# A change to a kernel

A Trainium2 kernel in raw Bass. Each change is traced through the code before it is run; then its result is given, and at the end why.

## The inputs

From the reference program:

~~~python
D_MODEL = 1024
BATCH = 1
SEQ = 1024
DEPTH = 1
DEC_BATCH = 8
DEC_SEQ = 4
PAST_LEN = 8192
PAGE_SIZE = 128
PLE_DIM = 256
GDN_WIDTH = D_MODEL // 2
GDN_HEAD_DIM = 128
GDN_HEADS = GDN_WIDTH // GDN_HEAD_DIM
GDN_QKV_DIM = 3 * GDN_WIDTH
GDN_CONV = 4
GDN_CHUNK = 64
SC_WIDTH = D_MODEL - GDN_WIDTH
SC_CONV = 3
D_FF = 4 * D_MODEL
EPS = 1e-6
OFF_QKV = 0
OFF_A = OFF_QKV + GDN_QKV_DIM
OFF_B = OFF_A + GDN_HEADS
OFF_Z = OFF_B + GDN_HEADS
OFF_SC_B = OFF_Z + GDN_WIDTH
OFF_SC_C = OFF_SC_B + SC_WIDTH
OFF_SC_H = OFF_SC_C + SC_WIDTH
IN_DIM = OFF_SC_H + SC_WIDTH
kernel_name = "hymba_gdn_shortconv_decode_step"
_drawn_inputs = setup_inputs
def setup_inputs(seed: int = 0) -> dict:
    key = jax.random.key(seed)
    ks = jax.random.split(key, 24)
    f32 = jnp.float32
    nrm = lambda k_, shape, scale: jax.random.normal(k_, shape, f32) * scale
    gain = lambda k_, shape: 1.0 + 0.02 * jax.random.normal(k_, shape, f32)
    a_init = jax.random.uniform(ks[10], (DEPTH, GDN_HEADS), f32, 1.0, 16.0)
    dt = jnp.exp(jax.random.uniform(ks[11], (DEPTH, GDN_HEADS), f32, np.log(1e-3), np.log(1e-1)))
    return {
        "x_prompt": nrm(ks[0], (BATCH, SEQ, D_MODEL), 1.0),
        "x_sample": nrm(ks[1], (DEC_BATCH, DEC_SEQ, D_MODEL), 1.0),
        "state_gdn_conv": nrm(ks[2], (DEPTH, DEC_BATCH, GDN_CONV - 1, GDN_QKV_DIM), 1.0),
        "state_gdn": nrm(ks[3], (DEPTH, DEC_BATCH, GDN_HEADS, GDN_HEAD_DIM, GDN_HEAD_DIM), 0.3),
        "state_sc_conv": nrm(ks[4], (DEPTH, DEC_BATCH, SC_CONV - 1, SC_WIDTH), 1.0),
        "p_prompt": nrm(ks[5], (DEPTH, BATCH, SEQ, PLE_DIM), 1.0),
        "p_sample": nrm(ks[6], (DEPTH, DEC_BATCH, DEC_SEQ, PLE_DIM), 1.0),
        "norm_mix": gain(ks[7], (DEPTH, D_MODEL)),
        "w_in": nrm(ks[8], (DEPTH, D_MODEL, IN_DIM), D_MODEL ** -0.5),
        "w_conv_qkv": nrm(ks[9], (DEPTH, GDN_CONV, GDN_QKV_DIM), GDN_CONV ** -0.5),
        "a_log": jnp.log(a_init),
        "dt_bias": dt + jnp.log(-jnp.expm1(-dt)),
        "w_gdn_norm": gain(ks[12], (DEPTH, GDN_HEAD_DIM)),
        "w_conv_sc": nrm(ks[13], (DEPTH, SC_CONV, SC_WIDTH), SC_CONV ** -0.5),
        "w_out": nrm(ks[14], (DEPTH, D_MODEL, D_MODEL), D_MODEL ** -0.5),
        "norm_mlp": gain(ks[15], (DEPTH, D_MODEL)),
        "w_up": nrm(ks[16], (DEPTH, D_MODEL, D_FF), D_MODEL ** -0.5),
        "w_down": nrm(ks[17], (DEPTH, D_FF, D_MODEL), D_FF ** -0.5),
        "norm_ple": gain(ks[18], (DEPTH, D_MODEL)),
        "w_ple_gate": nrm(ks[19], (DEPTH, D_MODEL, D_MODEL), D_MODEL ** -0.5),
        "w_ple_proj": nrm(ks[20], (DEPTH, PLE_DIM, D_MODEL), PLE_DIM ** -0.5),
        "norm_f": gain(ks[21], (D_MODEL,)),
    }
def setup_inputs(seed=0):
    import zlib
    import numpy as np
    out = dict(_drawn_inputs(seed))
    spreads = {}
    factors = {'w_gdn_norm': 8.0, 'norm_mlp': 3.749, 'norm_ple': 8.0, 'norm_f': 2.747}
    for name, (base, spread) in spreads.items():
        noise = np.random.default_rng([zlib.crc32(name.encode()), seed]).standard_normal(out[name].shape)
        drawn = base * np.exp(spread * noise) if base else spread * noise
        out[name] = jnp.asarray(drawn.astype(out[name].dtype))
    for name, factor in factors.items():
        out[name] = (out[name] * factor).astype(out[name].dtype)
    return out
~~~

## The kernel

This version passes the check below. Parts that the changes do not touch are left out, as marked.

~~~python
import concourse.bass as bass
from concourse import mybir
from contextlib import ExitStack
P = 128
D = 1024
KD = D // P
TP = 1024
NB = 8
NT = 4
TS = NB * NT
T = TP + TS
TH = T // 3
NTT = TP // P
H = 4
GW = H * P
QKV = 3 * GW
NQ = QKV // P
SCW = D - GW
NSC = SCW // P
CW = 4
SW = 3
PAD = CW - 1
SEG = PAD + NT
PRE = PAD + TP + NB * SEG
CV = PRE - PAD
FF = 4 * D
FC = 4
NFC = FF // P // FC
PLE = 256
KP = PLE // P
EPS = 1e-6
OFF_A = QKV
OFF_Z = OFF_A + 2 * H
OFF_SB = OFF_Z + GW
OFF_SC = OFF_SB + SCW
OFF_SH = OFF_SC + SCW
QSCALE = float(P) ** -0.5
LEVELS = 7
NPAR = NTT + 1
STEPS = (["begin0", "prep_norm0", "prep_kk0", "prep_norm1", "prep_kk1", "prep_x0", "prep_x1"]
         + [f"{w}{x}_{l}" for l in range(1, LEVELS) for w, x in (("y", 0), ("y", 1), ("z", 0), ("z", 1))]
         + [f"{s}{x}" for x in range(2) for s in ("s_in", "s_solve", "s_out", "s_norm")])
BODY_MM = 4 * KD * 9
FILL = {"begin0": 50, "prep_norm0": 38, "prep_norm1": 38, "prep_kk0": 16, "prep_kk1": 18, "prep_x0": 4, "prep_x1": 2,
# ... lines 45 to 49 left out
def fill_range(step):
    at = sum(FILL[s] for s in STEPS[:STEPS.index(step)])
    return at, at + FILL[step]
def thirds_after(step):
    a, b = fill_range(step)
    return [t for t in range(12) if a < 24 * (t + 1) <= b]
# ... lines 56 to 81 left out
        self.evacuated = sem("evacuated")
# ... lines 83 to 159 left out
        self.sq_made = sem("sq_made")
        self.ssq_added = sem("ssq_added")
# ... lines 162 to 173 left out
        self.p_lo_made = sem("p_lo_made")
        self.gate_made = sem("gate_made")
        self.x_scaled = sem("x_scaled")
        self.rt_mm = sem("rt_mm")
        self.rt_root = sem("rt_root")
        self.rt_ready = sem("rt_ready")
        self.y_turned = sem("y_turned")
        self.y_act = sem("y_act")
        self.y_dve = sem("y_dve")
def trunk(nc, x_p, x_s, st_qkv, st_gdn, st_sc, p_p, p_s, norm_mix, w_in, w_cq, a_log, dt_bias, w_gn, w_cs,
# ... lines 184 to 186 left out
    ALU, ACT = mybir.AluOpType, mybir.ActivationFunctionType
    MUL, ADD, SUB, MAX, MIN = ALU.mult, ALU.add, ALU.subtract, ALU.max, ALU.min
    ds = bass.ds
    z_dram = nc.dram_tensor("z_spill", (H, P, T), f32, kind="Internal").ap()
    y_dram = nc.dram_tensor("ysc_spill", (NSC * P, T), f32, kind="Internal").ap()
# ... lines 192 to 198 left out
    with ctx:
        def sb(name, shape, dt=f32, scope=ctx):
            return scope.enter_context(nc.sbuf_tensor(name, shape, dt))
        def sem(name):
            return ctx.enter_context(nc.semaphore(name))
# ... lines 204 to 208 left out
        ident = sb("ident", [P, P])
        ones = sb("ones", [P, P])
# ... lines 211 to 214 left out
        n_fin = sb("n_fin", [P, KD])
        eps = sb("eps", [P, 1])
        gnw = sb("gnw", [P, 1])
        r_tok = sb("r_tok", [P, NPAR])
# ... lines 219 to 250 left out
        S = sb("S", [P, H, P], scope=mixer)
        Tb = [sb(f"Tb{i}", [P, H, P], scope=mixer) for i in range(5)]
        kn = [sb(f"kn{x}", [P, H, P], scope=mixer) for x in range(2)]
        AT = [sb(f"AT{x}", [P, H, P], scope=mixer) for x in range(2)]
        PT = [sb(f"PT{x}", [P, H, P], scope=mixer) for x in range(2)]
        qg = [sb(f"qg{x}", [P, H, P], scope=mixer) for x in range(2)]
        X = [sb(f"X{x}", [P, H, P], scope=mixer) for x in range(2)]
        XT = [sb(f"XT{x}", [P, H, P], scope=mixer) for x in range(2)]
# ... lines 259 to 268 left out
        xres = sb("xres", [P, KD, T], scope=tail)
        ssq = sb("ssq", [P, T], scope=tail)
        tm = [sb(f"tm{i}", [P, TH], scope=tail) for i in range(2)]
        sq = [sb(f"sq{i}", [P, TH], scope=tail) for i in range(2)]
# ... lines 273 to 278 left out
        p_hi = sb("p_hi", [P, KP, T], f32r, scope=ple)
        p_lo = sb("p_lo", [P, KP, T], f32r, scope=ple)
        p_tok = [sb(f"p_tok{t}", [P, PLE], scope=ple) for t in range(NTT + 1)]
        gate = sb("gate", [P, H, T], scope=ple)
        y_tok = [sb(f"y_tok{i}", [P, D], scope=ple) for i in range(3)]
        ple.close()
        pg = [ctx.enter_context(nc.psum_tensor(f"pg{i}", [P, 512], f32)) for i in range(3)]
        bk = [ctx.enter_context(nc.psum_tensor(f"bk{i}", [P, 512], f32)) for i in range(5)]
# ... lines 287 to 289 left out
        y_sent = [sem(f"y_sent{i}") for i in range(3)]
        sm = Signals(sem)
        def at(base, p=0, step=1):
            return base if isinstance(p, int) and p == 0 else p * step + base
        def twelfths(b, p, q):
            return at(12 * b + q, p, 24)
        def cols(n):
            return slice(n * TH, (n + 1) * TH)
        def tokens(t):
            return P if t < NTT else TS
        def heads(ap):
            return ap.rearrange("p (h t) -> p h t", h=H)
        def spread(ap, n):
            return ap[:, :, None].to_broadcast([ap.shape[0], ap.shape[1], n])
        def samples(ap):
            return ap[:, PAD + TP:PRE].rearrange("p (b s) -> p b s", s=SEG)
        def sample_cv(ap):
            return samples(ap)[:, :, 0:NT]
        def flat(ap):
            return ap[:, :, :].rearrange("p h t -> p (h t)")
        SMALL = H * TS
        def hsmall(ap):
            return ap.rearrange("p (h t) -> p h t", h=H)
        U_QKV, U_B, U_OUT = 1, 1 + NQ, 1 + NQ + 16
        U_MLP = U_OUT + KD
        U_PLE = U_MLP + 8 * NFC
        N_UNITS = U_PLE + 10
        def up_unit(c):
            return U_MLP if c == 0 else U_MLP + 4 + 8 * (c - 1)
        def down_unit(c):
            return U_MLP + 8 * (c + 1) if c < NFC - 1 else U_MLP + 8 * NFC - 4
        MLP_ORDER = [("up", 0)]
        for _c in range(NFC):
            if _c + 1 < NFC:
                MLP_ORDER.append(("up", _c + 1))
            MLP_ORDER.append(("down", _c))
        WIDE = 2 * P
        CHAIN_ABS, CHAIN_LOG_A, CHAIN_G = 3, 20, 23
        PARAMS = 16 * (6 + CW + SW)
        ZEROED = 5
        STATES_OUT = 16 * (1 + 6 + 2)
        MASKS = 1
        block = ctx.enter_context(nc.Block())
        @block.sync
        def _(sp):
            def load_w(b, p, src, kt):
                if b >= 2 or not isinstance(p, int):
                    sp.wait_ge(sm.w_lo_made, at(b - 1, p, 2))
                dst = w_raw[b % 2][:, :, :].rearrange("p (k d) m -> p k (d m)", k=kt)
                sp.dma_start(dst, src).then_inc(raw_in[b % 2], 16)
            for t in range(NTT + 1):
                src = x_p[0, t * P:(t + 1) * P, :] if t < NTT else x_s.rearrange("b t d -> (b t) d")
                sp.dma_start(x_tok[t][0:tokens(t), :], src).then_inc(x_loaded[t], 16)
                if t == 0:
                    sp.dma_start(n_mix[:, :], norm_mix[0].rearrange("(k p) -> p k", p=P),
# ... lines 345 to 350 left out
            def load(dst, src):
                sp.dma_start(dst, src, allow_slow_non_contiguous=True).then_inc(sm.params_in, 16)
# ... lines 353 to 407 left out
            def load_xcol(x, i):
                f = ds(i * WIDE + x * P, P)
                sp.dma_start(x_col[x][:, 0:NTT, :], x_p[0].rearrange("(t p) d -> p t d", p=P)[:, :, f]) \
                    .then_inc(xcol_in[x], 16)
                sp.dma_start(x_col[x][0:TS, NTT, :], x_s.rearrange("b t d -> (b t) d")[:, f]) \
                    .then_inc(xcol_in[x], 16)
# ... lines 414 to 458 left out
        def _(pe):
            mm, turn = nc.tensor.matmul, nc.tensor.transpose
            def group(b, p, q, s, bank, terms):
                if 12 * b + q - 2 * s > 0:
                    pe.wait_ge(sm.evacuated, twelfths(b, p, q - 2 * s))
                for i, (w, a) in enumerate(terms):
                    last = mm(pg[bank][:, 0:TH], w, a, start=i == 0, stop=i == len(terms) - 1)
                last.then_inc(sm.mm_done, s)
            def panel_ready(b, p):
                pe.wait_ge(sm.w_lo_made, at(b + 1, p, 2))
            def parts(slot, kt, d, hi, lo, n):
                wh = w_hi[slot][:, :, :].rearrange("p (k d) m -> p k d m", k=kt)
                wl = w_lo[slot][:, :, :].rearrange("p (k d) m -> p k d m", k=kt)
                out = []
                for k in range(kt):
                    out += [(wh[:, k, d, :], hi[:, k, cols(n)]), (wh[:, k, d, :], lo[:, k, cols(n)]),
                            (wl[:, k, d, :], hi[:, k, cols(n)])]
                return out
            def unit(b, p, kt, hi, lo, ready=None, banks_out=None, then=None):
                panel_ready(b, p)
                per = KD // kt
                for d in range(per):
                    for n in range(3):
                        if ready is not None and d == 0:
                            pe.wait_ge(*ready(n))
                        if banks_out is not None and d == 0:
                            pe.wait_ge(sm.evacuated, banks_out[n])
                        s = 4 // per
                        group(b, p, (3 * d + n) * s, s, n, parts(b % 2, kt, d, hi, lo, n))
                        if then is not None and d == 0 and n == 1:
                            then()
# ... lines 490 to 556 left out
                def per_head(f):
                    for h in range(H):
                        last = f(h, slice(h * P, (h + 1) * P))
                    return last
# ... lines 561 to 621 left out
                    def out_head(h, s):
                        mm(bk[1][:, s], S[:, h, :], qg[x][:, h, :], start=True, stop=False)
                        return mm(bk[1][:, s], Tb[1][:, h, :], PT[x][:, h, :], start=False, stop=True)
# ... lines 625 to 632 left out
            def hs(h):
                return slice(h * TS, (h + 1) * TS)
# ... lines 635 to 657 left out
            def against_state(h):
                for b in range(NB):
                    c = (h * NB + b) * 8
                    last = mm(bk[4][:, c:c + 8], S_in[:, h, b, :], T4[0][:, c:c + 8], start=True, stop=True)
                return last
# ... lines 663 to 696 left out
            def state_product(i):
                pe.wait_ge(sm.q_pool, 6 + i)
                if i >= 4:
                    pe.wait_ge(sm.s_out_made, i - 3)
                mm(bk[i % 4][:, :], T4[0][0:TS, i // 2 * P:(i // 2 + 1) * P], by_seq[i % 4][0:TS, :, :],
                   start=True, stop=True).then_inc(sm.q_pe, 1)
# ... lines 703 to 726 left out
            def out_unit(x, i):
                b = U_OUT + x
                panel_ready(b, i)
                for n in range(3):
                    if not isinstance(i, int) or x > 0:
                        group(b, i, 4 * n, 4, n, parts(b % 2, KD, 0, act_hi, act_lo, n))
                    pe.wait_ge(sm.consts_made, 3)
                    pe.wait_ge(xcol_in[x], at(32, i, 32))
                    for t, a, e, c in pieces[n]:
                        last = turn(bk[n][:, c:c + e - a], x_col[x][a:e, t, :], ident[a:e, a:e])
                    last.then_inc(sm.xcol_turned if n == 2 else sm.xcol_turned3, 1)
# ... lines 738 to 743 left out
            def sum_squares():
                for n in range(3):
                    last = mm(bk[n][:, 0:TH], ones[:, :], ssq[:, cols(n)], start=True, stop=True)
                last.then_inc(sm.rms_mm, 1)
            def mlp_sums():
                pe.wait_ge(sm.ssq_added, 2 + 3 * KD)
                pe.wait_ge(sm.evacuated, 12 * U_MLP)
                sum_squares()
            def p_turns():
                pe.wait_ge(sm.p_loaded, 16 * (NTT + 1))
                pe.wait_ge(sm.rms_ready, 6)
                for k in range(KP):
                    for t in range(NTT):
                        turn(bk[2 * k + t // 4][:, (t % 4) * P:(t % 4 + 1) * P],
                             p_tok[t][:, k * P:(k + 1) * P], ident[:, :])
                for k in range(KP):
                    last = turn(bk[4][:, k * TS:(k + 1) * TS], p_tok[NTT][0:TS, k * P:(k + 1) * P],
                                ident[0:TS, 0:TS])
                last.then_inc(sm.p_turned, 1)
            def ple_sums():
                pe.wait_ge(sm.ssq_added, 2 + 6 * KD)
                sum_squares()
            for kind, c in MLP_ORDER:
# ... lines 767 to 772 left out
                elif kind == "up":
                    pe.wait_ge(sm.evacuated, 12 * u - 2)
                    with pe.Fori(0, FC // 2) as i:
                        for x in range(2):
# ... lines 777 to 780 left out
                            unit(u + x, i, FC, u_hi[c % 2], u_lo[c % 2],
                                 lambda n: (sm.u_lo_made, 2 + 3 * FC * (c + 1)))
            for hf in range(2):
                u = U_PLE + 5 * hf
                for i in range(2):
                    for x in range(2):
                        unit(u + x, i, KD, act_hi, act_lo, lambda n: (sm.split_lo, 3 * KD + KD * (n + 1)),
                             banks_out=[12 * u - (2, 1)[hf] * (2 - n) for n in range(3)] if i == x == 0 else None,
                             then={(0, 0, 0): ple_sums, (0, 1, 1): p_turns}.get((hf, i, x)))
                unit(u + 4, 0, KP, p_hi, p_lo, lambda n: (sm.p_lo_made, 6))
            pe.wait_ge(sm.ssq_added, 2 + 9 * KD)
            for t in range(NTT + 1):
                n = tokens(t)
                last = mm(bk[4][0:n, t:t + 1], ssq[:, t * P:t * P + n], ones[:, 0:1], start=True, stop=True)
            last.then_inc(sm.rt_mm, 1)
            pe.wait_ge(sm.x_scaled, 3 * KD)
            for t in range(NTT + 1):
                n = tokens(t)
                if t >= 2:
                    pe.wait_ge(sm.y_act, t - 1)
                    pe.wait_ge(sm.y_dve, t - 1)
                for k in range(KD):
                    last = turn(bk[2 * (t % 2) + k // 4][0:n, (k % 4) * P:(k % 4 + 1) * P],
                                xres[:, k, t * P:t * P + n], ident[:, :])
                last.then_inc(sm.y_turned, 1)
        @block.scalar
        def _(act):
            def op(out, in_, func, **kw):
                return nc.scalar.activation(out, in_, func, **kw)
            def split_w(b, p):
                if b >= 2:
                    act.wait_ge(sm.mm_done, twelfths(b - 1, p, 0))
                act.wait_ge(raw_in[b % 2], at(16 * (b // 2 + 1), p, 16))
                act.wait_ge(sm.consts_made, 3)
                op(w_hi[b % 2][:, :, :], w_raw[b % 2][:, :, :], ACT.Copy).then_inc(sm.w_hi_made, 1)
            def unit_done(b, p):
                if b + 2 + (2 * p if isinstance(p, int) else 0) < N_UNITS:
                    split_w(b + 2, p)
# ... lines 819 to 834 left out
            act.wait_ge(sm.x_squared, NTT + 1)
            op(r_tok[:, :], r_tok[:, :], ACT.Sqrt, scale=1.0 / D, bias=eps[:, 0:1]).then_inc(sm.x_root, 1)
            split_w(1, 0)
            act.wait_ge(sm.st_turned, 1)
# ... lines 839 to 852 left out
            act.wait_ge(sm.params_in, PARAMS)
            op(beta[:, :, :], par[:, :, H:2 * H], ACT.Exp, scale=-1.0).then_inc(sm.ab_exp, 1)
            op(alog[:, :], alog[:, :], ACT.Exp).then_inc(sm.ab_exp, 1)
            act.wait_ge(sm.chain, CHAIN_ABS)
            op(t_b[:, :, :], t_b[:, :, :], ACT.Exp, scale=-1.0).then_inc(sm.ab_exp, 1)
            with act.Fori(0, NQ // 2) as i:
                for x in range(2):
# ... lines 860 to 875 left out
                def chunk_cols(x):
                    return ds(j * 2 * P + x * P, P)
                def squares(x):
                    op(Tb[0][:, :, :], qkv[:, 0:H, chunk_cols(x)], ACT.Square).then_inc(sm.squared, 1)
                    op(Tb[1][:, :, :], qkv[:, H:2 * H, chunk_cols(x)], ACT.Square).then_inc(sm.squared, 1)
# ... lines 881 to 932 left out
            F = [flat(b) for b in Tb]
# ... lines 934 to 977 left out
            def rms(scale_count):
                act.wait_ge(sm.rms_mm, scale_count)
                for n in range(3):
                    op(r_b[:, cols(n)], bk[n][:, 0:TH], ACT.Ln, scale=1.0 / D, bias=eps[:, 0:1]) \
                        .then_inc(sm.rms_log, 1)
                for n in range(3):
                    act.wait_ge(sm.rms_log, 3 * scale_count)
                    op(r_b[:, cols(n)], r_b[:, cols(n)], ACT.Exp, scale=-0.5).then_inc(sm.rms_ready, 1)
            def split_x(gain, n):
                for k in range(KD):
                    op(act_hi[:, k, cols(n)], xres[:, k, cols(n)], ACT.Copy, scale=gain[:, k:k + 1]) \
                        .then_inc(sm.split_hi, 1)
# ... lines 990 to 992 left out
            def out_pair(i):
                last = isinstance(i, int)
                for x in range(2):
                    b = U_OUT + x
                    def residual(n):
                        act.wait_ge(sm.xcol_turned if n == 2 else sm.xcol_turned3,
                                    at(x + 1, i, 2) if n == 2 else at(2 * x + n + 1, i, 4))
                        act.wait_ge(sm.consts_made, 3)
                        op(xres[:, ds(2 * i + x, 1), cols(n)].rearrange("p a t -> p (a t)"), bk[n][:, 0:TH],
                           ACT.Copy).then_inc(sm.xr_copied, 1)
# ... lines 1003 to 1008 left out
                    for n in range(3):
                        g = 3 * x + n
                        if n == 2:
                            unit_done(b, i)
                        act.wait_ge(sm.evacuated, twelfths(b, i, 4 * n + 4))
                        act.wait_ge(sm.ssq_added, at(g + 1, i, 6))
                        if x == 0:
                            op(token[:, 16 + n:17 + n], token[:, 13:14], ACT.Copy)
                        op(sq[g % 2][:, :], x_flat[:, ds(i * 2 * T + x * T + n * TH, TH)], ACT.Square) \
                            .then_inc(sm.sq_made, 1)
                        if splits:
                            split_x(n_mlp, n)
# ... lines 1021 to 1027 left out
            for kind, c in MLP_ORDER:
                u = up_unit(c) if kind == "up" else down_unit(c)
                if kind == "up":
                    with act.Fori(0, FC // 2) as i:
                        for x in range(2):
                            for n in range(3):
                                g = 3 * x + n
                                base = ups + g + 1
                                act.wait_ge(sm.evacuated, twelfths(u + x, i, 4 * n + 4))
                                act.wait_ge(sm.u_lo_made, at(base, i, 6))
                                op(sq[g % 2][:, :], tm[g % 2][:, :], ACT.Square).then_inc(sm.usq_made, 1)
                                act.wait_ge(sm.usq_made, at(2 + base, i, 6))
                                if c >= 2 and n == 0:
                                    act.wait_ge(sm.mm_done, 12 * (down_unit(c - 2) + 4))
                                act.wait_ge(sm.consts_made, 3)
                                op(u_hi[c % 2][:, ds(2 * i + x, 1), cols(n)].rearrange("p a t -> p (a t)"),
                                   sq[g % 2][:, :], ACT.Copy).then_inc(sm.u_hi_made, 1)
                            unit_done(u + x, i)
                    ups += 3 * FC
# ... lines 1047 to 1050 left out
                else:
                    for i in range(2):
                        for x in range(2):
                            for g in range(6):
                                act.wait_ge(sm.evacuated, twelfths(u + x, i, 2 * g + 2))
                                act.wait_ge(sm.ssq_added, at(3 * KD + 6 * x + g + 1, i, 12))
                                op(sq[g % 2][:, :], xres[:, 4 * i + 2 * x + g // 3, cols(g % 3)], ACT.Square) \
                                    .then_inc(sm.sq_made, 1)
                                if i == x == 1 and g >= 3:
                                    split_x(n_ple, g - 3)
                            unit_done(u + x, i)
            rms(2)
            def p_high():
                act.wait_ge(sm.p_turned, 1)
                for k in range(KP):
                    for i in range(2):
                        op(p_hi[:, k, i * 512:(i + 1) * 512], bk[2 * k + i][:, :], ACT.Copy) \
                            .then_inc(sm.p_hi_made, 1)
                for k in range(KP):
                    op(p_hi[:, k, TP:T], bk[4][:, k * TS:(k + 1) * TS], ACT.Copy).then_inc(sm.p_hi_made, 1)
            for hf in range(2):
                u = U_PLE + 5 * hf
                def gates(i):
                    for x in range(2):
                        for n in range(3):
                            act.wait_ge(sm.evacuated, twelfths(u + x, i, 4 * n + 4))
                            act.wait_ge(sm.consts_made, 3)
                            op(gate[:, ds(2 * i + x, 1), cols(n)].rearrange("p a t -> p (a t)"),
                               tm[(3 * x + n) % 2][:, :], ACT.Sigmoid).then_inc(sm.gate_made, 1)
                            if (hf, i, x, n) == (0, 1, 1, 1):
                                p_high()
                        unit_done(u + x, i)
                for i in range(2):
                    gates(i)
                for g in range(12):
                    k = 4 * hf + g // 3
                    act.wait_ge(sm.x_made, 12 * hf + g + 1)
                    act.wait_ge(sm.ssq_added, 6 * KD + 12 * hf + g + 1)
                    op(sq[g % 2][:, :], xres[:, k, cols(g % 3)], ACT.Square).then_inc(sm.sq_made, 1)
                    act.wait_ge(sm.sq_made, 6 * KD + 12 * hf + g + 1)
                    op(xres[:, k, cols(g % 3)], xres[:, k, cols(g % 3)], ACT.Copy, scale=n_fin[:, k:k + 1]) \
                        .then_inc(sm.x_scaled, 1)
                unit_done(u + 4, 0)
            act.wait_ge(sm.rt_mm, 1)
            op(r_tok[:, 0:NTT], bk[4][:, 0:NTT], ACT.Sqrt, scale=1.0 / D, bias=eps[:, 0:1]).then_inc(sm.rt_root, 1)
            op(r_tok[0:TS, NTT:NPAR], bk[4][0:TS, NTT:NPAR], ACT.Sqrt, scale=1.0 / D, bias=eps[0:TS, 0:1]) \
                .then_inc(sm.rt_root, 1)
            act.wait_ge(sm.rt_ready, 1)
            for t in range(NTT + 1):
                n = tokens(t)
                act.wait_ge(sm.y_turned, t + 1)
                if t >= 3:
                    act.wait_ge(y_sent[t % 3], 16 * (t // 3))
                op(y_tok[t % 3][0:n, 0:512], bk[2 * (t % 2)][0:n, :], ACT.Copy, scale=r_tok[0:n, t:t + 1]) \
                    .then_inc(sm.y_act, 1)
        @block.vector
        def _(dve):
            tt, ts_, stt = nc.vector.tensor_tensor, nc.vector.tensor_scalar, nc.vector.scalar_tensor_tensor
            def split_w(b, p):
                dve.wait_ge(sm.w_hi_made, at(b + 1, p, 2))
                tt(w_lo[b % 2][:, :, :], w_raw[b % 2][:, :, :], w_hi[b % 2][:, :, :].bitcast(f32), SUB) \
                    .then_inc(sm.w_lo_made, 1)
            def unit_done(b, p):
                if b + 2 + (2 * p if isinstance(p, int) else 0) < N_UNITS:
                    split_w(b + 2, p)
            def product_ready(b, p, q):
                dve.wait_ge(sm.mm_done, twelfths(b, p, q))
            steps = [0]
            def link(ins):
                steps[0] += 1
                ins.then_inc(sm.chain, 1)
                dve.wait_ge(sm.chain, steps[0])
# ... lines 1123 to 1137 left out
            dve.wait_ge(sm.x_root, 1)
            nc.vector.reciprocal(r_tok[:, :], r_tok[:, :]).then_inc(sm.r_made, 1)
            dve.wait_ge(sm.r_made, 1)
            dve.wait_ge(sm.xlo_odd, NTT + 1)
            dve.wait_ge(sm.xlo_even, NTT + 1)
            for i in range(2):
                tt(Tb[i][:, :, :], ident[:, None, :].to_broadcast([P, 4, P]), spread(r_tok[:, 4 * i:4 * i + 4], P),
                   MUL).then_inc(sm.rdiag_made, 1)
            ts_(Tb[2][0:TS, 0, 0:TS], ident[0:TS, 0:TS], r_tok[0:TS, NTT:NPAR], None, MUL).then_inc(sm.rdiag_made, 1)
            split_w(1, 0)
            dve.wait_ge(sm.r_ready, 3)
            for n in range(3):
                product_ready(0, 0, 4 * n + 4)
                tt(cv[0][0:8, cols(n)], pg[n][0:8, 0:TH], r_b[0:8, cols(n)], MUL).then_inc(sm.evacuated, 4)
            unit_done(0, 0)
            dve.wait_ge(sm.ab_copied, 2)
# ... lines 1154 to 1173 left out
            def to_columns(buf, n, b, p, inc):
                a = n * TH
                e = min(a + TH, TP)
                last = tt(buf[:, PAD + a:PAD + e], pg[n][:, 0:e - a], r_b[:, a:e], MUL)
                if n == 2:
                    last = tt(samples(buf)[:, :, PAD:SEG], pg[n][:, e - a:TH].rearrange("p (b t) -> p b t", t=NT),
                              r_b[:, TP:T].rearrange("p (b t) -> p b t", t=NT), MUL)
                last.then_inc(sm.evacuated, inc)
# ... lines 1182 to 1192 left out
                    def tap(w):
                        return cq_w[:, j, w:w + 1].rearrange("p a w -> p (a w)")
# ... lines 1195 to 1205 left out
            def chunk(ap, c):
                return ap[:, c, :].rearrange("p a h -> p (a h)")
# ... lines 1208 to 1235 left out
                def diagonal(x):
                    tt(X[x][:, :, :], ident[:, None, :].to_broadcast([P, H, P]),
                       spread(chunk(g_tok, ds(2 * j + x, 1)), P), MUL).then_inc(sm.diag_made, 1)
# ... lines 1239 to 1298 left out
            F = [flat(b) for b in Tb]
# ... lines 1300 to 1319 left out
            def by_sequence(ap):
                return ap.rearrange("p (hb t) -> p hb t", t=NT)
# ... lines 1322 to 1362 left out
            def split_x(gain, n, count):
                for k in range(KD):
                    dve.wait_ge(sm.split_hi, count + KD * n + k + 1)
                    stt(act_lo[:, k, cols(n)], xres[:, k, cols(n)], gain[:, k:k + 1],
                        act_hi[:, k, cols(n)].bitcast(f32), MUL, SUB).then_inc(sm.split_lo, 1)
            def rows(ap):
                return ap.rearrange("p a t -> p (a t)")
            def out_pair(i):
                for x in range(2):
                    b = U_OUT + x
                    for n in range(3):
                        product_ready(b, i, 4 * n + 4)
                        dve.wait_ge(sm.xr_copied, at(3 * x + n + 1, i, 6))
                        x_t = rows(xres[:, ds(2 * i + x, 1), cols(n)])
                        tt(x_t, x_t, pg[n][:, 0:TH], ADD).then_inc(sm.evacuated, 4)
                        if isinstance(i, int) and x == 1:
                            split_x(n_mlp, n, 0)
                    unit_done(b, i)
# ... lines 1381 to 1384 left out
            for kind, c in MLP_ORDER:
                u = up_unit(c) if kind == "up" else down_unit(c)
                if kind == "up":
                    with dve.Fori(0, FC // 2) as i:
                        for x in range(2):
                            for n in range(3):
# ... lines 1391 to 1395 left out
                                stt(tm[g % 2][:, :], pg[n][:, 0:TH], 0.0, r_b[:, cols(n)], MAX, MUL) \
                                    .then_inc(sm.evacuated, 4)
                                dve.wait_ge(sm.u_hi_made, at(ups + g + 1, i, 6))
                                k = ds(2 * i + x, 1)
                                tt(rows(u_lo[c % 2][:, k, cols(n)]), sq[g % 2][:, :],
                                   rows(u_hi[c % 2][:, k, cols(n)]).bitcast(f32), SUB).then_inc(sm.u_lo_made, 1)
                            unit_done(u + x, i)
                    ups += 3 * FC
                else:
                    def down_pair(i):
                        for x in range(2):
                            for g in range(6):
                                product_ready(u + x, i, 2 * g + 2)
                                x_t = rows(xres[:, ds(4 * i + 2 * x + g // 3, 1), cols(g % 3)])
                                tt(x_t, x_t, pg[g % 3][:, 0:TH], ADD).then_inc(sm.evacuated, 2)
                                if c == NFC - 1 and i == x == 1 and g >= 3:
                                    split_x(n_ple, g - 3, 3 * KD)
                            unit_done(u + x, i)
                    if c < NFC - 1:
                        with dve.Fori(0, 2) as i:
                            down_pair(i)
                    else:
                        for i in range(2):
                            down_pair(i)
            def p_low():
                for k in range(KP):
                    for i in range(2):
                        dve.wait_ge(sm.p_hi_made, 2 * k + i + 1)
                        tt(p_lo[:, k, i * 512:(i + 1) * 512], bk[2 * k + i][:, :],
                           p_hi[:, k, i * 512:(i + 1) * 512].bitcast(f32), SUB).then_inc(sm.p_lo_made, 1)
                for k in range(KP):
                    dve.wait_ge(sm.p_hi_made, 3 * KP)
                    tt(p_lo[:, k, TP:T], bk[4][:, k * TS:(k + 1) * TS], p_hi[:, k, TP:T].bitcast(f32), SUB) \
                        .then_inc(sm.p_lo_made, 1)
            for hf in range(2):
                u = U_PLE + 5 * hf
                def gates(i):
                    for x in range(2):
                        for n in range(3):
                            g = 3 * x + n
                            if hf == 0:
                                dve.wait_ge(sm.rms_ready, 3 + n + 1)
                            product_ready(u + x, i, 4 * n + 4)
                            dve.wait_ge(sm.gate_made, at(12 * hf + g + 1, i, 6))
                            tt(tm[g % 2][:, :], pg[n][:, 0:TH], r_b[:, cols(n)], MUL).then_inc(sm.evacuated, 4)
                            if (hf, i, x, n) == (0, 1, 1, 1):
                                p_low()
                        unit_done(u + x, i)
                for i in range(2):
                    gates(i)
                dve.wait_ge(sm.gate_made, 12 * (hf + 1) + 2)
                for g in range(12):
                    product_ready(u + 4, 0, g + 1)
                    tt(tm[g % 2][:, :], pg[g % 3][:, 0:TH], gate[:, g // 3, cols(g % 3)], MUL).then_inc(sm.evacuated, 1)
                    dve.wait_ge(sm.evacuated, twelfths(u + 4, 0, g + 1))
                    x_t = xres[:, 4 * hf + g // 3, cols(g % 3)]
                    tt(x_t, x_t, tm[g % 2][:, :], ADD).then_inc(sm.x_made, 1)
                unit_done(u + 4, 0)
            dve.wait_ge(sm.rt_root, 2)
            nc.vector.reciprocal(r_tok[:, :], r_tok[:, :]).then_inc(sm.rt_ready, 1)
            dve.wait_ge(sm.rt_ready, 1)
            for t in range(NTT + 1):
                n = tokens(t)
                dve.wait_ge(sm.y_turned, t + 1)
                if t >= 3:
                    dve.wait_ge(y_sent[t % 3], 16 * (t // 3))
                ts_(y_tok[t % 3][0:n, 512:D], bk[2 * (t % 2) + 1][0:n, :], r_tok[0:n, t:t + 1], None, MUL) \
                    .then_inc(sm.y_dve, 1)
        @block.gpsimd
        def _(pool):
            tt, copy = nc.gpsimd.tensor_tensor, nc.gpsimd.tensor_copy
            nc.gpsimd.memset(ident[:, :], 0.0).then_inc(sm.made, 1)
            nc.gpsimd.memset(ones[:, :], 1.0).then_inc(sm.consts_made, 1)
            nc.gpsimd.memset(eps[:, :], EPS).then_inc(sm.consts_made, 1)
            pool.wait_ge(sm.made, 1)
            nc.gpsimd.affine_select(out=ident[:, :], in_=ident[:, :], compare_op=ALU.not_equal, fill=1.0,
                                    base=0, pattern=[[-1, P]], channel_multiplier=1).then_inc(sm.consts_made, 1)
            nc.gpsimd.memset(r_tok[:, :], 1.0).then_inc(sm.r_tok_set, 1)
            nc.gpsimd.memset(token[:, 13:14], 0.0).then_inc(sm.r_tok_set, 1)
            free = [(sm.silu_made, 2), (sm.conv_step, 8), (sm.y_made, 3), (sm.last_kept, 1),
# ... lines 1476 to 1497 left out
            made = [5 + 2 * LEVELS]
            def keep(ap, base, pattern, mult):
                pool.wait_ge(sm.made, made[0])
                nc.gpsimd.affine_select(out=ap, in_=ap, compare_op=ALU.is_ge, fill=0.0, base=base,
                                        pattern=pattern, channel_multiplier=mult).then_inc(sm.made, 1)
                made[0] += 1
# ... lines 1504 to 1520 left out
            def sequences(ap, n):
                return ap.rearrange("p a (b w) -> p (a b) w", w=n)
# ... lines 1523 to 1581 left out
            def all_heads(m):
                return m[:, None, :].to_broadcast([P, H, P])
            with pool.Fori(0, NSC) as j:
                for step in STEPS:
# ... lines 1586 to 1588 left out
                    def level(l):
                        tt(Tb[2 + x][:, :, :], AT[x][:, :, :], all_heads(m_lev[l]), MUL).then_inc(sm.lt_made, 1)
# ... lines 1591 to 1603 left out
                    elif step.startswith("prep_kk"):
                        pool.wait_ge(sm.at_made, c1)
                        tt(XT[x][:, :, :], AT[x][:, :, :], all_heads(m_lev[0]), MUL).then_inc(sm.xt_made, 1)
                        pool.wait_ge(sm.xt_made, at(2 * x + 1, j, 4))
                        tt(XT[x][:, :, :], all_heads(ident), XT[x][:, :, :], SUB).then_inc(sm.xt_made, 1)
                    elif step.startswith("prep_x"):
                        level(1)
# ... lines 1611 to 1619 left out
            def small(ap):
                return hsmall(ap[0:TS, 0:SMALL])
            def small_mask(m):
                return m[0:TS, None, 0:TS].to_broadcast([TS, H, TS])
# ... lines 1624 to 1630 left out
            pool.wait_ge(sm.q_pool, 4)
            tt(small(XT0), small_mask(ident), small(XT0), SUB).then_inc(sm.q_pool, 1)
            for i in range(NSC):
                pool.wait_ge(sm.mix_y_hi, i + 1)
# ... lines 1635 to 1639 left out
            pool.wait_ge(sm.q_dve, 10)
            for i in range(2 * H):
                if i >= 4:
                    pool.wait_ge(sm.q_pe, 6 + i)
                tt(by_seq[i % 4][0:TS, :, :],
                   F2[0:TS, None, i // 2 * P:(i // 2 + 1) * P].to_broadcast([TS, 4, P]),
                   spread(m_bat[:, 4 * (i % 2):4 * (i % 2) + 4], P), MUL).then_inc(sm.q_pool, 1)
            def zero_sums():
                nc.gpsimd.memset(ssq[:, :], 0.0).then_inc(sm.ssq_zeroed, 1)
            def add_squares(g, base, i=0, step=0):
                n = g % 3
                pool.wait_ge(sm.sq_made, at(base + g + 1, i, step))
                tt(ssq[:, cols(n)], ssq[:, cols(n)], sq[g % 2][:, :], ADD).then_inc(sm.ssq_added, 1)
            pool.wait_ge(sm.sample_states_out, 16 * H)
            zero_sums()
            pool.wait_ge(sm.ssq_zeroed, 1)
            with pool.Fori(0, KD // 2) as i:
                for g in range(6):
                    add_squares(g, 0, i, 6)
            for r in range(1, 3):
                pool.wait_ge(sm.rms_mm, r)
                zero_sums()
                pool.wait_ge(sm.ssq_zeroed, r + 1)
                with pool.Fori(0, KD // 2) as i:
                    for g in range(6):
                        add_squares(g, r * 3 * KD, i, 6)
def kernel(**inputs):
    import numpy as np
    import concourse.bacc as bacc
    from concourse.bass_utils import run_bass_kernel_spmd as run
    nc = bacc.Bacc("TRN2", target_bir_lowering=False, num_devices=1)
    names = ["x_prompt", "x_sample", "state_gdn_conv", "state_gdn", "state_sc_conv", "p_prompt", "p_sample",
             "norm_mix", "w_in", "w_conv_qkv", "a_log", "dt_bias", "w_gdn_norm", "w_conv_sc", "w_out",
             "norm_mlp", "w_up", "w_down", "norm_ple", "w_ple_gate", "w_ple_proj", "norm_f"]
    outs = [(1, TP, D), (NB, NT, D), (1, 1, PAD, QKV), (1, 1, H, P, P), (1, 1, SW - 1, SCW),
            (1, NB, PAD, QKV), (1, NB, H, P, P), (1, NB, SW - 1, SCW)]
    arrays, args = {}, []
    for name in names:
        a = np.ascontiguousarray(inputs[name])
        if name in ("w_in", "w_out", "w_up", "w_down", "w_ple_gate", "w_ple_proj"):
            a = a.reshape(a.shape[1:])
        arrays[f"in_{name}"] = a
        args.append(nc.dram_tensor(f"in_{name}", a.shape, mybir.dt.float32, kind="ExternalInput").ap())
    for i, shape in enumerate(outs):
        args.append(nc.dram_tensor(f"out_{i}", shape, mybir.dt.float32, kind="ExternalOutput").ap())
    trunk(nc, *args)
    r = run(nc, [arrays], core_ids=[0])
    return tuple(r.results[0][f"out_{i}"] for i in range(len(outs)))
~~~

## The check

Each version is built for the chip and then run in the instruction-level simulator with its race detector on. The run must end, and the outputs must be finite and agree with the reference within bounds. A version can fail by a data race, a semaphore race, a deadlock, NaN or inf, wrong values, a read of memory that it has not written, or a refusal by the build. The simulator fills memory that was never written with NaN and refuses most reads of bytes that still belong to an earlier tile. The race detector takes semaphore waits and drains, with what follows from them, as order. Queue order serves between TensorE's matmuls and transposes, except in the row-tile case below; on another engine it does not order a compute instruction's write after an earlier compute instruction's read, whatever the distance. It also counts as data races, when nothing orders them, two engines on one PSUM bank and 32-partition quadrant, reads included; two matmuls from different row tiles of one tiling mode into one bank and quadrant; and two Pool instructions in which different Q7 cores both read or both write the same 16 partitions, the cores being counted from each operand's start partition. A wait on an engine's compute instruction covers its earlier compute instructions. Most reads of SBUF or PSUM bytes last written under another tensor's name are refused, padding included.

## Change 1, to the kernel above

~~~diff
--- before.py
+++ after.py
@@ -323,6 +323,9 @@
             if _c + 1 < NFC:
                 MLP_ORDER.append(("up", _c + 1))
             MLP_ORDER.append(("down", _c))
+        LAST_TILES = (range(0, 2), range(2, 5), range(5, NTT + 1))
+        def last_product(hf, g):
+            return (g // 3, g % 3) if hf == 0 else (g % 4, g // 4)
         WIDE = 2 * P
         CHAIN_ABS, CHAIN_LOG_A, CHAIN_G = 3, 20, 23
         PARAMS = 16 * (6 + CW + SW)
@@ -787,22 +790,35 @@
                         unit(u + x, i, KD, act_hi, act_lo, lambda n: (sm.split_lo, 3 * KD + KD * (n + 1)),
                              banks_out=[12 * u - (2, 1)[hf] * (2 - n) for n in range(3)] if i == x == 0 else None,
                              then={(0, 0, 0): ple_sums, (0, 1, 1): p_turns}.get((hf, i, x)))
-                unit(u + 4, 0, KP, p_hi, p_lo, lambda n: (sm.p_lo_made, 6))
-            pe.wait_ge(sm.ssq_added, 2 + 9 * KD)
-            for t in range(NTT + 1):
-                n = tokens(t)
-                last = mm(bk[4][0:n, t:t + 1], ssq[:, t * P:t * P + n], ones[:, 0:1], start=True, stop=True)
-            last.then_inc(sm.rt_mm, 1)
-            pe.wait_ge(sm.x_scaled, 3 * KD)
-            for t in range(NTT + 1):
-                n = tokens(t)
-                if t >= 2:
-                    pe.wait_ge(sm.y_act, t - 1)
-                    pe.wait_ge(sm.y_dve, t - 1)
-                for k in range(KD):
-                    last = turn(bk[2 * (t % 2) + k // 4][0:n, (k % 4) * P:(k % 4 + 1) * P],
-                                xres[:, k, t * P:t * P + n], ident[:, :])
-                last.then_inc(sm.y_turned, 1)
+                if hf == 0:
+                    unit(u + 4, 0, KP, p_hi, p_lo, lambda n: (sm.p_lo_made, 6))
+            def last_norm(third):
+                pe.wait_ge(sm.ssq_added, 2 + 6 * KD + 12 + 4 * (third + 1))
+                if third > 0:
+                    pe.wait_ge(sm.rt_root, third)
+                for t in LAST_TILES[third]:
+                    n = tokens(t)
+                    last = mm(bk[4][0:n, t:t + 1], ssq[:, t * P:t * P + n], ones[:, 0:1], start=True, stop=True)
+                last.then_inc(sm.rt_mm, 1)
+                pe.wait_ge(sm.x_scaled, 12 + 4 * (third + 1))
+                for t in LAST_TILES[third]:
+                    n = tokens(t)
+                    if t >= 2:
+                        pe.wait_ge(sm.y_act, t - 1)
+                        pe.wait_ge(sm.y_dve, t - 1)
+                    for k in range(KD):
+                        last = turn(bk[2 * (t % 2) + k // 4][0:n, (k % 4) * P:(k % 4 + 1) * P],
+                                    xres[:, k, t * P:t * P + n], ident[:, :])
+                    last.then_inc(sm.y_turned, 1)
+            b = U_PLE + 9
+            panel_ready(b, 0)
+            for g in range(12):
+                d, n = last_product(1, g)
+                group(b, 0, g, 1, g % 3, parts(b % 2, KP, d, p_hi, p_lo, n))
+                if g == 7:
+                    last_norm(0)
+            last_norm(1)
+            last_norm(2)
         @block.scalar
         def _(act):
             def op(out, in_, func, **kw):
@@ -1060,6 +1076,22 @@
                                     split_x(n_ple, g - 3)
                             unit_done(u + x, i)
             rms(2)
+            def last_norm(third):
+                tiles = LAST_TILES[third]
+                a, e = tiles[0], min(tiles[-1] + 1, NTT)
+                act.wait_ge(sm.rt_mm, third + 1)
+                op(r_tok[:, a:e], bk[4][:, a:e], ACT.Sqrt, scale=1.0 / D, bias=eps[:, 0:1]).then_inc(sm.rt_root, 1)
+                if third == 2:
+                    op(r_tok[0:TS, NTT:NPAR], bk[4][0:TS, NTT:NPAR], ACT.Sqrt, scale=1.0 / D, bias=eps[0:TS, 0:1]) \
+                        .then_inc(sm.rt_root, 1)
+                act.wait_ge(sm.rt_ready, third + 1)
+                for t in tiles:
+                    n = tokens(t)
+                    act.wait_ge(sm.y_turned, t + 1)
+                    if t >= 3:
+                        act.wait_ge(y_sent[t % 3], 16 * (t // 3))
+                    op(y_tok[t % 3][0:n, 0:512], bk[2 * (t % 2)][0:n, :], ACT.Copy, scale=r_tok[0:n, t:t + 1]) \
+                        .then_inc(sm.y_act, 1)
             def p_high():
                 act.wait_ge(sm.p_turned, 1)
                 for k in range(KP):
@@ -1083,26 +1115,19 @@
                 for i in range(2):
                     gates(i)
                 for g in range(12):
-                    k = 4 * hf + g // 3
+                    d, n = last_product(hf, g)
+                    k = 4 * hf + d
                     act.wait_ge(sm.x_made, 12 * hf + g + 1)
                     act.wait_ge(sm.ssq_added, 6 * KD + 12 * hf + g + 1)
-                    op(sq[g % 2][:, :], xres[:, k, cols(g % 3)], ACT.Square).then_inc(sm.sq_made, 1)
+                    op(sq[g % 2][:, :], xres[:, k, cols(n)], ACT.Square).then_inc(sm.sq_made, 1)
                     act.wait_ge(sm.sq_made, 6 * KD + 12 * hf + g + 1)
-                    op(xres[:, k, cols(g % 3)], xres[:, k, cols(g % 3)], ACT.Copy, scale=n_fin[:, k:k + 1]) \
+                    op(xres[:, k, cols(n)], xres[:, k, cols(n)], ACT.Copy, scale=n_fin[:, k:k + 1]) \
                         .then_inc(sm.x_scaled, 1)
+                    if (hf, g) == (1, 9):
+                        last_norm(0)
                 unit_done(u + 4, 0)
-            act.wait_ge(sm.rt_mm, 1)
-            op(r_tok[:, 0:NTT], bk[4][:, 0:NTT], ACT.Sqrt, scale=1.0 / D, bias=eps[:, 0:1]).then_inc(sm.rt_root, 1)
-            op(r_tok[0:TS, NTT:NPAR], bk[4][0:TS, NTT:NPAR], ACT.Sqrt, scale=1.0 / D, bias=eps[0:TS, 0:1]) \
-                .then_inc(sm.rt_root, 1)
-            act.wait_ge(sm.rt_ready, 1)
-            for t in range(NTT + 1):
-                n = tokens(t)
-                act.wait_ge(sm.y_turned, t + 1)
-                if t >= 3:
-                    act.wait_ge(y_sent[t % 3], 16 * (t // 3))
-                op(y_tok[t % 3][0:n, 0:512], bk[2 * (t % 2)][0:n, :], ACT.Copy, scale=r_tok[0:n, t:t + 1]) \
-                    .then_inc(sm.y_act, 1)
+            last_norm(1)
+            last_norm(2)
         @block.vector
         def _(dve):
             tt, ts_, stt = nc.vector.tensor_tensor, nc.vector.tensor_scalar, nc.vector.scalar_tensor_tensor
@@ -1417,6 +1442,19 @@
                     else:
                         for i in range(2):
                             down_pair(i)
+            def last_norm(third):
+                tiles = LAST_TILES[third]
+                dve.wait_ge(sm.rt_root, (1, 2, 4)[third])
+                v = r_tok[:, tiles[0]:tiles[-1] + 1]
+                nc.vector.reciprocal(v, v).then_inc(sm.rt_ready, 1)
+                dve.wait_ge(sm.rt_ready, third + 1)
+                for t in tiles:
+                    n = tokens(t)
+                    dve.wait_ge(sm.y_turned, t + 1)
+                    if t >= 3:
+                        dve.wait_ge(y_sent[t % 3], 16 * (t // 3))
+                    ts_(y_tok[t % 3][0:n, 512:D], bk[2 * (t % 2) + 1][0:n, :], r_tok[0:n, t:t + 1], None, MUL) \
+                        .then_inc(sm.y_dve, 1)
             def p_low():
                 for k in range(KP):
                     for i in range(2):
@@ -1445,22 +1483,17 @@
                     gates(i)
                 dve.wait_ge(sm.gate_made, 12 * (hf + 1) + 2)
                 for g in range(12):
+                    d, n = last_product(hf, g)
                     product_ready(u + 4, 0, g + 1)
-                    tt(tm[g % 2][:, :], pg[g % 3][:, 0:TH], gate[:, g // 3, cols(g % 3)], MUL).then_inc(sm.evacuated, 1)
+                    tt(tm[g % 2][:, :], pg[g % 3][:, 0:TH], gate[:, d, cols(n)], MUL).then_inc(sm.evacuated, 1)
                     dve.wait_ge(sm.evacuated, twelfths(u + 4, 0, g + 1))
-                    x_t = xres[:, 4 * hf + g // 3, cols(g % 3)]
+                    x_t = xres[:, 4 * hf + d, cols(n)]
                     tt(x_t, x_t, tm[g % 2][:, :], ADD).then_inc(sm.x_made, 1)
+                    if (hf, g) == (1, 9):
+                        last_norm(0)
                 unit_done(u + 4, 0)
-            dve.wait_ge(sm.rt_root, 2)
-            nc.vector.reciprocal(r_tok[:, :], r_tok[:, :]).then_inc(sm.rt_ready, 1)
-            dve.wait_ge(sm.rt_ready, 1)
-            for t in range(NTT + 1):
-                n = tokens(t)
-                dve.wait_ge(sm.y_turned, t + 1)
-                if t >= 3:
-                    dve.wait_ge(y_sent[t % 3], 16 * (t // 3))
-                ts_(y_tok[t % 3][0:n, 512:D], bk[2 * (t % 2) + 1][0:n, :], r_tok[0:n, t:t + 1], None, MUL) \
-                    .then_inc(sm.y_dve, 1)
+            last_norm(1)
+            last_norm(2)
         @block.gpsimd
         def _(pool):
             tt, copy = nc.gpsimd.tensor_tensor, nc.gpsimd.tensor_copy
@@ -1646,8 +1679,8 @@
                    spread(m_bat[:, 4 * (i % 2):4 * (i % 2) + 4], P), MUL).then_inc(sm.q_pool, 1)
             def zero_sums():
                 nc.gpsimd.memset(ssq[:, :], 0.0).then_inc(sm.ssq_zeroed, 1)
-            def add_squares(g, base, i=0, step=0):
-                n = g % 3
+            def add_squares(g, base, i=0, step=0, third=None):
+                n = g % 3 if third is None else third
                 pool.wait_ge(sm.sq_made, at(base + g + 1, i, step))
                 tt(ssq[:, cols(n)], ssq[:, cols(n)], sq[g % 2][:, :], ADD).then_inc(sm.ssq_added, 1)
             pool.wait_ge(sm.sample_states_out, 16 * H)
@@ -1660,9 +1693,11 @@
                 pool.wait_ge(sm.rms_mm, r)
                 zero_sums()
                 pool.wait_ge(sm.ssq_zeroed, r + 1)
-                with pool.Fori(0, KD // 2) as i:
+                with pool.Fori(0, KD // 2 if r == 1 else 2) as i:
                     for g in range(6):
                         add_squares(g, r * 3 * KD, i, 6)
+            for g in range(12):
+                add_squares(g, 6 * KD + 12, third=last_product(1, g)[1])
 def kernel(**inputs):
     import numpy as np
     import concourse.bacc as bacc
~~~

### Trace

1. The hunks in order.
 - Constants: adds `LAST_TILES` (tiles 0-1, 2-4, 5-8) and `last_product`, which gives (g//3, g%3) in half 0 and (g%4, g//4) in half 1.
 - PE: unit U_PLE+9 becomes an explicit loop over 12 groups on `pg[g % 3]`. `last_norm(0)` follows g = 7, and the other thirds come after g = 11. It touches `bk[0..4]`, `ssq`, `xres`, `rt_mm`, `rt_root`, `x_scaled`, `y_turned`.
 - ACT: adds `last_norm(third)`, called after g = 9 and at the end. Squares and scaling use the new (d, n).
 - DVE: adds `last_norm(third)` with reciprocals on slices of `r_tok`. The gate product and the add into `xres` use (d, n).
 - Pool: `add_squares` gains `third`. The r = 2 loop runs 2 trips, then 12 unrolled adds follow.

2. Sizes. T = 1056, TH = 352, NTT = 8. Tiles 0-1 are tokens 0-255, inside third 0 (0-351). Tiles 2-4 are 256-639, inside thirds 0-1 (0-703). Tiles 5-8 are 640-1055. Each call therefore needs only finished thirds.

3. Are the PE groups ordered on their banks? `group(b, 0, g, 1, g % 3, ...)` waits for `evacuated` at 12b+g-2. At g = 3 that is 12b+1, so product 0 has left bank 0. At g = 7 it is 12b+5, product 4 out of bank 1. At g = 11 it is 12b+9, product 8 out of bank 2. At g = 0 the wait of 12b-2 is met only by the previous unit's last step of 4, at 12b. The DVE evacuates in the same g order, and its d, n match those of PE. This closes.

4. PE `last_norm(0)`: `ssq_added` at 2+48+12+4 = 66. The leading 2 is confirmed by `pe.wait_ge(sm.ssq_added, 2 + 3 * KD)` after 24 adds: the counter is 2 ahead of the adds. Hence 66 means 64 real adds, which is half-1 adds 0-3, all of third 0. `x_scaled` at 16 means 12 of half 0 and four of half 1, so k = 0..7 of third 0 are scaled. Thirds 1 and 2 wait for 70/20 and 74/24, correct likewise.

5. Can the calls deadlock? PE stops after g = 7 for adds and scales of g = 0..3, which need only products 0-3. PE then issues 8 to 11 once the DVE has evacuated up to g = 8. DVE and ACT enter `last_norm(0)` after g = 9 and need `rt_mm` 1, `rt_root` 1, `y_turned` 2, all produced by PE before g = 8 or by each other in order. Product 11 needs `evacuated` 12b+9, reached before the DVE enters. No cycle appears.

6. Bank 4: could PE write while ACT reads? PE waits `rt_root` at 1 before third 1 and at 2 before third 2, after ACT's reads of columns 0:2 and 2:5. The earlier contents from `p_turns` were read by ACT and DVE before `p_lo_made` 6, awaited in half 0. `start=True` clears written bits and keeps the data, by the Trainium skill's PSUM page. Columns 0:2, 2:5, 5:8 and [0:32, 8] are each written before being read. Banks 0-3 for t = 0, 1 were last read before `p_lo_made` 6. For t >= 2, the waits on `y_act` and `y_dve` at t-1 cover tile t-2.

7. `r_tok`: the DVE waits `rt_root` at 1, 2, 4, matching one, one and two increments. Reciprocals cover 0:2, 2:5, 5:9, and `rt_ready` 1, 2, 3 orders the readers. Rows 32-127 of column 8 still hold finite older values, as before. The slices are disjoint between thirds.

8. `xres`: PE transposes of tokens 0-255 can overlap in time with DVE adds and ACT scaling for n = 1, that is columns 352 to 703. Third 1 reads 256-639 after third 1 is scaled, while third 2 is at 704 and up. Disjoint.

9. Pool: counts first. Half 0 adds wait `sq_made` 49..60 over 2 trips of 6. The unrolled ones wait 60+g+1 = 61..72. The parity `sq[g % 2]` agrees with ACT. The line is `tt(ssq[:, cols(n)], ssq[:, cols(n)], sq[g % 2][:, :], ADD).then_inc(sm.ssq_added, 1)`, a read and write of the same columns.

10. What orders add g+1 after add g, now that n = g//4 puts four consecutive adds on one third? Pool has no wait on `ssq_added`; its only wait is for `sq_made` 60+g+2. ACT raises that after `act.wait_ge(sm.ssq_added, 6 * KD + 12 * hf + g + 1)`. For g = 1 in half 1 this is 62, and with the counter 2 ahead it means 60 real adds, i.e. only half 0. Add 0 brings it to 63, which nobody has awaited. So add 1 may begin with the write of add 0 to `ssq[:, 0:352]` unordered against its read and write.

11. Is another path present? ACT also waits `x_made` 14, from the DVE. The DVE waits on `mm_done`, `evacuated` and `gate_made`, and PE waits on `ssq_added` only after g = 7. None depends on add 0. The same gap holds for g = 2, 3 and, in third 1, for 5 after 4: ACT's wait at g = 5 is 66, which is adds 0-3 only.

12. Did the old order have this gap? Previously n = g % 3, so the same columns returned after three adds. Add g+3 waits a square made after adds up to g+1, which covers add g. The order came through ACT. The new column order removes that distance.

13. Could Pool's queue serve instead? The Trainium skill says completion of one Pool instruction does not hold back the next, though each Q7 core handles its own 16 partitions in sequence, so silicon may well give correct sums here. The check, however, takes waits and drains as order and, between compute instructions, gives queue order only to TensorE's matmuls and transposes. The kernel itself places waits on such pairs: `pool.wait_ge(sm.made, 1)` between memset and select on `ident`, and `pool.wait_ge(sm.xt_made, at(2 * x + 1, j, 4))` between two operations on `XT`.

14. Omitted lines: the SP stores of `y_tok` and the origin of the 2 early `ssq_added` counts are left out; printed waits fix the latter. The forecast is a data race on `ssq` between consecutive Pool adds of half 1, at add 1 against add 0. It exists on every schedule, since no wait anywhere covers it. No deadlock or miscount competes with it.

Verdict before the run: it fails with a data race (chance of passing: 7 in 100).

### Result

The version failed with a data race.

~~~text
RaceCondition: Single-core race (core 0)
READ(ssq) without proper synchronization with prior op WRITE(ssq) which is Pool instruction #351, but this READ is only synchronized with Pool instructions through #350.
Prior Instruction I-12757 :  PL TensorTensor wait:S[sq_made]>=61 out=[dt.float32@ssq_set:[[1056, 128], [1, 352]]] in=[dt.float32@ssq_set:[[1056, 128], [1, 352]], dt.float32@sq0_set:[[352, 128], [1, 352]]] op=AluOpType.add  update:S[ssq_added]++1
Current Instruction I-12759 :  PL TensorTensor wait:S[sq_made]>=62 out=[dt.float32@ssq_set:[[1056, 128], [1, 352]]] in=[dt.float32@ssq_set:[[1056, 128], [1, 352]], dt.float32@sq1_set:[[352, 128], [1, 352]]] op=AluOpType.add  update:S[ssq_added]++1
~~~

## Trying a fix

Steps 10 to 13 found it: Pool #351 is half 1's add 0 (`sq_made` 61), and the unordered reader is add 1 (`sq_made` 62), both on `ssq[:, 0:352]`. The repair must await add g-1, whose count is 2 + 60 + g; all repeated-third adds need it.

~~~diff
--- before.py
+++ after.py
@@ -1682,4 +1682,6 @@
             def add_squares(g, base, i=0, step=0, third=None):
                 n = g % 3 if third is None else third
+                if third is not None:
+                    pool.wait_ge(sm.ssq_added, 2 + base + g)
                 pool.wait_ge(sm.sq_made, at(base + g + 1, i, step))
                 tt(ssq[:, cols(n)], ssq[:, cols(n)], sq[g % 2][:, :], ADD).then_inc(sm.ssq_added, 1)
~~~

With base 60, add g waits for 62 + g: 62 for add 0, 63 for add 1, up to 73 for add 11. Each value is reached by Pool's earlier adds, so no new cycle forms. The 2 early increments come from left-out lines, but PE's printed waits rely on them too. What remains is a fault hidden behind this one in the new tail, in `bk[4]`, `r_tok` or a semaphore; the printed waits appear to cover those. Chance of passing: 88 in 100.

The patched version passed the check.

The pass confirms the missing order between neighbouring Pool adds; the patched version was not run on a chip. The patch cures the fault. It waits before all 12 adds, though adds 0, 4 and 8 start on another third than the add before them, so their waits add order beyond what the pair rule needs. It keeps the whole change. No other printed place shows the same slip.

## Why change 1 failed

The deciding rule comes from the check's text: waits and drains make order, and queue order serves between TensorE instructions, not between two Pool adds.

In the passing kernel n = g % 3. The same columns came back three adds later, and ACT's wait for the square of add g+3 covered adds up to g+1, hence add g.

Whether the unpatched version does harm on a chip was not tested. Both adds start at partition 0, so each core rereads only its own partitions. The Trainium skill's GPSIMD page measures stale reads where a different core wrote the partitions.

The trace in hindsight. Steps 10 and 11 decided it, and both hold. Step 12 correctly found what protected the old order.

Step 14 notes that the source of the 2 early counts is left out, but printed waits such as `2 + 3 * KD` fix it. The result settles that the checker wants a wait here, the doubt of step 13. The chip's behaviour stays open. The later unprotected pairs, such as add 5 after add 4, are not named by the message; the patched version's wait covers them as well. No second fault was named, and the pass agrees with steps 3 to 8.

To carry over. When a change reorders accumulations into one SBUF buffer so that the same columns recur sooner, recount which earlier add each wait really covers, including any head start of the counter. A slack of one add is safe only while neighbouring adds touch different columns, unless a further wait or an explicit drain orders them.
